# A change to a kernel

A Trainium2 kernel in raw Bass. Each change is traced through the code before it is run; then its result is given, and at the end why.

## The inputs

From the reference program:

~~~python
D_MODEL = 1024
BATCH = 1
SEQ = 256
DEPTH = 2
N_META = 16
BLOCK = 128
PAD = BLOCK - N_META
ROPE_THETA = 10000.0
NORM_EPS = 1e-6
MASK_VALUE = -1e30
MLA_HEADS = 8
MLA_Q_LORA = 256
MLA_KV_LORA = 128
MLA_NOPE = 64
MLA_ROPE = 32
MLA_V = 64
MLA_QK = MLA_NOPE + MLA_ROPE
SB_HEADS = 8
SB_HEAD_DIM = 64
DIFF_HEADS = 4
DIFF_HEAD_DIM = 64
DIFF_V_DIM = 2 * DIFF_HEAD_DIM
N_BRANCHES = 3
MLA_OUT = MLA_HEADS * MLA_V
SB_OUT = SB_HEADS * SB_HEAD_DIM
DIFF_QK = DIFF_HEADS * 2 * DIFF_HEAD_DIM
DIFF_OUT = DIFF_HEADS * DIFF_V_DIM
BRANCH_WIDTH = MLA_OUT + SB_OUT + DIFF_OUT
D_FF = 4 * D_MODEL
IN_SIZES = (MLA_Q_LORA, MLA_KV_LORA, MLA_ROPE,
            SB_OUT, SB_OUT, SB_OUT,
            DIFF_QK, DIFF_QK, DIFF_OUT,
            N_BRANCHES * D_MODEL)
IN_COLS = sum(IN_SIZES)
GRID_W = 64
CTX_LEN = 256
N_MIXERS = 4
MIX_RET, MIX_NAT, MIX_POOL, MIX_SWA = 0, 1, 2, 3
N_RET = len(range(MIX_RET, DEPTH, N_MIXERS))
N_NAT = len(range(MIX_NAT, DEPTH, N_MIXERS))
def setup_inputs(seed=0):
    out = dict(first_inputs(seed))
    for name, value in second_inputs(seed + 1).items():
        if name != "x":
            out[name + "_2"] = value
    return out
def setup_inputs(seed=0):
    import zlib
    import numpy as np
    out = dict(_drawn_inputs(seed))
    spreads = {}
    factors = {'ln1_g': 2.728,
     'mla_cq_norm_g': 8.0,
     'mla_ckv_norm_g': 8.0,
     'mla_q_norm_g': 8.0,
     'mla_k_norm_g': 8.0,
     'diff_q_norm_g': 5.307,
     'diff_k_norm_g': 5.942,
     'diff_lambda': 3.595,
     'diff_out_norm_g': 5.27,
     'gate_b': 8.0,
     'b_mod_2': 8.0,
     'norm_g_2': 8.0,
     'ret_gn_g_2': 8.0,
     'nat_rpb_2': 64.0,
     'final_norm_g_2': 8.575}
    for name, (base, spread) in spreads.items():
        noise = np.random.default_rng([zlib.crc32(name.encode()), seed]).standard_normal(out[name].shape)
        drawn = base * np.exp(spread * noise) if base else spread * noise
        out[name] = jnp.asarray(drawn.astype(out[name].dtype))
    for name, factor in factors.items():
        out[name] = (out[name] * factor).astype(out[name].dtype)
    return out
~~~

## The kernel

This version passes the check below. Parts that the changes do not touch are left out, as marked.

~~~python
from contextlib import ExitStack, contextmanager
import math
import numpy as np
import concourse.bass as bass
from concourse import mybir
F32 = mybir.dt.float32
F32R = mybir.dt.float32r
ACT = mybir.ActivationFunctionType
ALU = mybir.AluOpType
AX = mybir.AxisListType.X
P = 128
D = 1024
NC = D // P
NX, NM, NCTX = 256, 16, 256
T1 = NX + NM
T2 = NX + NCTX
DEPTH = 2
FF1 = 4096 // P
FF2 = 2816 // P
# ... lines 20 to 22 left out
RH, RQK, RV = 4, 256, 512
NH, GW = 16, 64
# ... lines 25 to 28 left out
RAW, AHEAD, BANKS = 4, 3, 4
MODT = 9 * NC
# ... lines 31 to 42 left out
R_COS, R_SIN, R_A, R_B, R_F, R_G = 0, 256, 512, 1024, 1536, 2048
# ... lines 44 to 51 left out
P_DEC = P_GN + RH * RV // P
P_FG = P_DEC + 2 * RH
# ... lines 54 to 62 stand in the diff
assert UNIT_FILLS + len(SPREAD_FILL) == 16
UNIT_LAG = 2
# ... lines 65 to 69 left out
def parts(n, cuts):
    at = (0,) + cuts + (n,)
    return [(a, b - a) for a, b in zip(at, at[1:])]
# ... lines 73 to 78 left out
        self.static, self.reg, self.per, self.entry = 0, None, 0, 0
    def add(self, n=1):
        self.static += n
# ... lines 82 to 84 left out
    def slot(self, n, ahead=0):
        assert self.reg is None or self.per % n == 0
        return (self.static + ahead) % n
    def round(self, n):
        s = self.static // n
        return s if self.reg is None or not self.per else self.reg * (self.per // n) + s
# ... lines 91 to 93 left out
        self.panel, self.split, self.tile = Count(), Count(), Count()
        self.seen = {}
    def count(self, sem):
        return self.seen.setdefault(sem.name, Count())
    def take(self, sem, n=1, lag=0):
        c = self.count(sem)
        c.add(n)
        if c.reg is not None or c.static > lag:
            self.eng.wait_ge(sem, c.value(lag))
    def settle(self, sem):
        c = self.count(sem)
        if c.reg is not None or c.static:
            self.eng.wait_ge(sem, c.value())
# ... lines 107 to 119 left out
def build_program(nc, t):
    ctx = ExitStack()
    with ctx:
# ... lines 123 to 133 left out
        xhi, xlo = sb("xhi", NC * T2, F32R), sb("xlo", NC * T2, F32R)
# ... lines 135 to 139 left out
        sq = sb("sq", 2 * T2)
        tmp = sb("tmp", 2 * T2)
# ... lines 142 to 147 left out
        sm = sb("small", 64)
# ... lines 149 to 152 left out
        def ar(name, at, floats, dt=F32):
            assert at + floats <= AW, (name, at + floats)
            return nc.alloc_sbuf_tensor_at(name, [P, floats], dt, offset=arena0 + 4 * at)
# ... lines 156 to 181 left out
        ghi, glo = ar("ghi", 0, FF2 * T2, F32R), ar("glo", FF2 * T2, FF2 * T2, F32R)
        qk2 = ar("qk2", 0, RH * 4 * T2)
        v2 = ar("v2", 8192, 4 * RH * RV)
# ... lines 185 to 190 stand in the diff
        vn = ar("vn", 6144, 4 * D)
        nhi, nlo = ar("nhi", 10240, 8 * NX, F32R), ar("nlo", 12288, 8 * NX, F32R)
# ... lines 193 to 198 left out
        def bank(b, lo=0, hi=512, p0=0, p1=P):
            return ps[p0:p1, b * 512 + lo:b * 512 + hi]
# ... lines 201 to 203 left out
        bank_free = [sem(f"bank_evacuated{i}") for i in range(BANKS)]
        const_in, tables_in, small_in, up_in, ctx_in, rtab_in, out_in, bias_made = (
            sem(n) for n in ("constants_landed", "tables_landed", "x_landed", "mla_up_weights_landed", "context_landed", "retention_tables_landed", "output_stored", "bias_by_column_stored"))
        hi_split, lo_split, panel_done, tile_done, mod_done = (
            sem(n) for n in ("weights_hi_split", "weights_lo_split", "panel_products_done", "tile_inside_panel_done", "mod_panel_products_done"))
        eps_set, silu_c, mod2_ready, mod_step = (sem(n) for n in ("eps_set", "silu_c_ready", "gains_and_gates_ready", "modulation_steps"))
        acc_ready, sc_used, gate_ready = sem("squares_accumulated"), sem("attention_scores_masked"), sem("gates_ready")
# ... lines 211 to 213 left out
        part_d, part_hi, part_lo = (sem(n) for n in ("hidden_ready", "hidden_hi_ready", "hidden_lo_ready"))
# ... lines 215 to 225 left out
        dk_e, rope_ready, r_arg, r_e, r_s, r_p, r_o, r_mu, r_cen, r_sq, r_var, r_rs, r_gn = (
            sem("retention_" + n) for n in ("decay_exp", "rope", "decay_exponents", "decays", "scores", "decayed_scores", "out", "out_sums", "centred", "squares", "square_sums", "roots", "normed"))
        n_s, n_mx, n_e, n_p, n_t, n_pt, n_o, n_hi, n_lo = (
            sem("neighbour_" + n) for n in ("scores", "biased_and_row_maxima", "exps", "probs", "transposed", "transposed_copied", "out", "out_hi", "out_lo"))
        wide_free = sem("wide_tiles_evacuated")
# ... lines 231 to 235 left out
        def wait_tiles(lane):
            for b in range(BANKS):
                k = (lane.tile.static - b + BANKS - 1) // BANKS
                if k > 0:
                    lane.eng.wait_ge(bank_free[b], k)
# ... lines 241 to 271 left out
        def _(pool):
# ... lines 273 to 276 left out
            def mod_group(g, last=False):
# ... lines 278 to 288 left out
                for q in range(4):
# ... lines 290 to 308 left out
                    if q < 2 or not last:
                        pool.wait_ge(mod_step, g * MS + steps)
                        at = g * 4 + (q + 2)
                        src = t["mod"][at, :, :] if isinstance(at, int) else t["mod"][bass.ds(at, 1), :, :].rearrange("a p n -> p (a n)")
                        pool.dma_start(modraw[:, s * PW:(s + 1) * PW], src).then_inc(mod_landed[s], 16)
# ... lines 314 to 326 stand in the diff
            for hh in range(NH):
                if hh >= 4:
                    pool.wait_ge(n_mx, 4 * (hh // 2 - 1))
# ... lines 330 to 336 left out
        def _(pe):
            lane = Lane(pe)
            ones, ident = con[:, C_ONES:C_ONES + P], con[:, C_ID:C_ID + P]
            def three(out, w_hi, w_lo, x_hi, x_lo, start, stop):
                pe.matmul(out, w_hi, x_hi, start=start, stop=False)
                pe.matmul(out, w_hi, x_lo, start=False, stop=False)
                return pe.matmul(out, w_lo, x_hi, start=False, stop=stop)
            def panel():
                s = lane.panel.slot(RAW)
                lane.panel.add()
                pe.wait_ge(lo_split, lane.panel.value())
                return (lambda u, n=P: whi[:, s * PW + u * P:s * PW + u * P + n],
                        lambda u, n=P: wlo[:, s * PW + u * P:s * PW + u * P + n])
            def new_bank():
                b, r = lane.tile.slot(BANKS), lane.tile.round(BANKS)
                if not isinstance(r, int) or r > 0:
                    pe.wait_ge(bank_free[b], r)
                lane.tile.add()
                return b
            def mod_group():
                b = new_bank()
                lane.take(mod_step, MS)
                for j in range(4):
                    for s in range(2):
# ... lines 361 to 369 stand in the diff
                    wh, wl = pans[j]
# ... lines 371 to 379 stand in the diff
                    tiles_run(count, x_hi, x_lo, T, w, first and i == 0)
# ... lines 381 to 397 stand in the diff
                        for _ in range(4):
                            one()
                for _ in range(rest):
                    one()
            def feature(T):
                b = new_bank()
                wh, wl = panel()
                for k in range(NC):
                    last = three(bank(b, 0, T), wh(k), wl(k), xhi[:, k * T1:k * T1 + T], xlo[:, k * T1:k * T1 + T], k == 0, k == NC - 1)
                last.then_inc(panel_done, 1)
            def token_quarter(banks, q, tok, w):
                wh, wl = panel()
# ... lines 410 to 417 left out
                last.then_inc(panel_done, 1)
            def token_tiles(groups, tok, w):
                for _ in range(groups):
                    banks = [new_bank() for _ in tok]
                    for q in range(4):
                        token_quarter(banks, q, tok, w)
            def stats_first(T):
# ... lines 425 to 440 stand in the diff
                    b = new_bank()
                    for k in range(K):
                        if m == 0 and ready is not None and k in (0, K - 2, K - 1):
                            lane.take(ready, 1 if k else K - 2)
                        if u == 0:
                            wh, wl = panel()
                        last = three(bank(b, 0, T), wh(u), wl(u), x_hi[:, k * w:k * w + T], x_lo[:, k * w:k * w + T], k == 0, k == K - 1)
                        u = (u + 1) % 8
                        if u == 0:
                            last.then_inc(panel_done, 1)
                        elif k == K - 1:
                            last.then_inc(tile_done, 1)
                        if k == K // 2 and m == NC - 1 and norm:
                            stats_first(norm)
# ... lines 455 to 461 stand in the diff
                    z = C_ROW + 31 - c // 2
                    last = pe.matmul(bank(4, 0, T1, 0, 2), con[:, z:z + 2], sq[:, c * T1:(c + 1) * T1], start=(c == 0), stop=(c == 2))
# ... lines 464 to 547 left out
            stats_last(T1)
            pe.wait_ge(tables_in, 16)
# ... lines 550 to 556 stand in the diff
                feature(T1)
                low_rank_roots()
# ... lines 559 to 653 left out
                def branch(mp, br):
                    wh, wl = panel()
# ... lines 656 to 667 left out
                for hh in range(DH):
                    pe.matmul(bank(4 + hh, 0, T1), ident[0:DH, hh:hh + 1].broadcast_to([DH, P]), rs[0:DH, 0:T1], start=True, stop=True).then_inc(do_b, 1)
                branch(0, 1)
                for mp, br in BRANCH_ORDER[2:]:
                    if (mp, br) == (0, 2):
                        lane.take(olo_ready, DH)
                    branch(mp, br)
# ... lines 675 to 691 stand in the diff
                            q = (r * 4 + kk) * T2
                            k = (r * 4 + 2 + kk) * T2
# ... lines 694 to 729 stand in the diff
                token_tiles(1, tok, T2)
# ... lines 731 to 733 left out
                def nat_scores(g):
                    c, tt = divmod(g, 2)
                    for j in range(2):
                        p0 = 64 * j
                        pe.matmul(bank(g % 2 * 2 + j), qn[p0:p0 + 64, c * NX + tt * P:c * NX + (tt + 1) * P], kn[p0:p0 + 64, c * T2:(c + 1) * T2], start=True, stop=True).then_inc(n_s, 1)
                def nat_values(g):
                    c, tt = divmod(g, 2)
                    pe.wait_ge(n_pt, 2 * g + 2)
                    if tt == 0 and c >= 2:
                        pe.wait_ge(n_lo, c - 1)
                    for i in range(4):
                        for j in range(2):
                            v = i * D + (2 * c + j) * 64
                            last = pe.matmul(bank(6 + c % 2, tt * P, (tt + 1) * P, 64 * j, 64 * j + 64), vn[:, v:v + 64], npt[:, j * 512 + i * P:j * 512 + (i + 1) * P], start=(i == 0), stop=(i == 3))
                    last.then_inc(n_o, 1)
# ... lines 749 to 754 stand in the diff
                        if g:
# ... lines 756 to 758 left out
                            last = pe.transpose(bank(4 + j, i * P, (i + 1) * P), nsc[:, a + i * P:a + (i + 1) * P], ident)
# ... lines 760 to 770 stand in the diff
            lane = Lane(act)
            def split():
                if lane.split.reg is None and lane.split.static >= n_panels:
                    return
                s = lane.split.slot(RAW)
                act.wait_ge(landed[s], (lane.split.round(RAW) + 1) * 16)
                act.activation(whi[:, s * PW:(s + 1) * PW], raw[:, s * PW:(s + 1) * PW], ACT.Copy).then_inc(hi_split, 1)
                lane.split.add()
            def next_panel(before=None):
                lane.panel.add()
                act.wait_ge(panel_done, lane.panel.value())
                if before:
                    before()
                split()
            def panels(n, body=None, extra=(), tiles_each=1, first=0):
# ... lines 786 to 798 left out
            def col(tens, i, w, n):
                return tens[:, i * w:i * w + n] if isinstance(i, int) else tens[:, bass.ds(i * w, n)]
# ... lines 801 to 842 left out
            act.activation(cs[:, :], par[:, P_C:P_C + 2 * NC], ACT.Silu).then_inc(silu_c, 1)
            def load_up(layer):
                act.dma_start(wuq[:, :], t["wuq"][layer, :, :]).then_inc(up_in, 16)
                act.dma_start(wukv[:, :], t["wukv"][layer, :, :]).then_inc(up_in, 16)
            load_up(0)
            for _ in range(AHEAD):
# ... lines 849 to 855 stand in the diff
                first = lane.tile.static
                panels(3)
                for i in range(3):
                    wait_tile(lane, first + i)
                act.activation(sq[:, 0:3 * T1], cqkv[:, :], ACT.Square).then_inc(low_sq, 1)
# ... lines 861 to 864 left out
                act.activation(rs[0:2, 0:T1], bank(4, 0, T1, 0, 2), ACT.Sqrt, bias=eps[0:2, 0:1], scale=con[0:2, C_RS2:C_RS2 + 1]).then_inc(low_rs, 1)
# ... lines 866 to 1077 left out
            def shifts(layer, j, T):
                def of(c):
                    at = layer * 2 * MODT + ((j * 3) * NC + c) * 2
# ... lines 1081 to 1087 stand in the diff
                    act.activation(tmp[:, (b // 2) * T2:(b // 2) * T2 + T], bank(b, 0, T), ACT.Silu).then_inc(bank_free[b], 1)
                    lane.tile.add()
# ... lines 1090 to 1092 left out
                    act.activation(col(ghi, i, T2, T), sq[:, (b // 2) * T2:(b // 2) * T2 + T], ACT.Copy).then_inc(part_hi, 1)
# ... lines 1094 to 1098 left out
                residual(FF2, T, norm_, mod_after)
            def block2():
# ... lines 1101 to 1107 stand in the diff
                def qk_copy(i0):
                    def body(i):
                        b = lane.tile.slot(BANKS)
                        hd, c = divmod(i, 2)
                        act.activation(qk2[:, (hd * 4 + i0 + c) * T2:(hd * 4 + i0 + c + 1) * T2], bank(b), ACT.Copy, scale=1.0 if i0 == 0 else RQK ** -0.5).then_inc(bank_free[b], 1)
                    return body
                for i0 in (0, 2):
                    for i in range(8):
                        lane.tile.add(i0 * 4 + i in MOD_TILES_R)
# ... lines 1117 to 1122 stand in the diff
                    def evacuate():
# ... lines 1124 to 1139 stand in the diff
                    for c in range(4):
                        b = lane.tile.slot(BANKS)
                        lane.take(r_o)
                        act.activation(qk2[:, (r * 4 + c) * T2:(r * 4 + c + 1) * T2], bank(b), ACT.Copy).then_inc(bank_free[b], 1)
                        lane.tile.add()
                    for c in range(4):
# ... lines 1146 to 1169 stand in the diff
                    b = lane.tile.slot(BANKS)
                    act.activation(col(qn, i, NX, NX), bank(b, 0, NX), ACT.Copy, scale=64 ** -0.5).then_inc(bank_free[b], 1)
                panels(8, q_copy)
                def k_copy(i):
                    b = lane.tile.slot(BANKS)
                    act.activation(col(kn, i, T2, T2), bank(b), ACT.Copy).then_inc(bank_free[b], 1)
# ... lines 1176 to 1178 left out
                def evacuate():
                    for tt in range(4):
                        b = lane.tile.slot(BANKS)
                        if tt % 2 == 0:
                            act.activation(vn[:, tt * D:tt * D + 512], bank(b), ACT.Copy).then_inc(bank_free[b], 1)
                        lane.tile.add()
# ... lines 1185 to 1218 left out
        def _(dve):
# ... lines 1220 to 1223 left out
            def split():
                if lane.split.reg is None and lane.split.static >= n_panels:
                    return
                s = lane.split.slot(RAW)
                lane.split.add()
                dve.wait_ge(hi_split, lane.split.value())
                dve.tensor_tensor(wlo[:, s * PW:(s + 1) * PW], raw[:, s * PW:(s + 1) * PW], whi[:, s * PW:(s + 1) * PW].bitcast(F32), ALU.subtract).then_inc(lo_split, 1)
            def next_panel(before=None):
                lane.panel.add()
                dve.wait_ge(panel_done, lane.panel.value())
                if before:
                    before()
                split()
            def panels(n, body=None, extra=(), tiles_each=1, first=0, before=None):
                def one(i):
                    next_panel(before and (lambda: before(i)))
                    if body:
                        body(i)
                    lane.tile.add(tiles_each)
# ... lines 1243 to 1249 left out
            def col(tens, i, w, n):
                return tens[:, i * w:i * w + n] if isinstance(i, int) else tens[:, bass.ds(i * w, n)]
            def own(b):
                dve.wait_ge(bank_free[b], lane.tile.round(BANKS) + 1)
# ... lines 1254 to 1340 left out
            def copy(dst, b, scale=None, p0=0, p1=P, n=T1):
                if scale is None:
                    dve.tensor_copy(dst, bank(b, 0, n, p0, p1)).then_inc(bank_free[b], 1)
                else:
                    dve.tensor_scalar(dst, bank(b, 0, n, p0, p1), scale, None, ALU.mult).then_inc(bank_free[b], 1)
# ... lines 1346 to 1353 left out
            dve.wait_ge(const_in, 32)
            dve.wait_ge(tables_in, 16)
# ... lines 1356 to 1362 stand in the diff
                    b = lane.tile.slot(BANKS)
                    if i < 3:
                        copy(cqkv[:, i * T1:(i + 1) * T1], b)
                    elif i == 3:
                        copy(krope[64:96, :], b, None, 64, 96)
                        wait_tile(lane, lane.tile.static)
                        dve.tensor_copy(km[64:96, :].rearrange("p (h n) -> p h n", h=MH), krope[64:96, :].unsqueeze(1).broadcast_to([32, MH, T1])).then_inc(kr_ready, 1)
# ... lines 1370 to 1621 left out
            def mod_at(layer, j, kind):
                return layer * 2 * MODT + (j * 3 + kind) * NC * 2
            def gains2(layer, j, T):
                at = (layer * 3 + j) * NC * 2
                return lambda c: [(s * NX, NX, gsc[:, at + 2 * c + s:at + 2 * c + s + 1]) for s in range(T // NX)]
            def shifts(layer, j, T):
                at = mod_at(layer, j, 0)
                return lambda c: [(s * NX, NX, modv[:, at + 2 * c + s:at + 2 * c + s + 1]) for s in range(T // NX)]
            def add2(layer, j):
                at = mod_at(layer, j, 2)
                def update(m, b, T):
                    for s in range(T // NX):
                        x = h[:, m * T2 + s * NX:m * T2 + (s + 1) * NX]
                        last = dve.scalar_tensor_tensor(x, bank(b, s * NX, (s + 1) * NX), modv[:, at + 2 * m + s:at + 2 * m + s + 1], x, ALU.mult, ALU.add)
# ... lines 1636 to 1642 stand in the diff
                    v, w_ = tmp[:, (a // 2) * T2:(a // 2) * T2 + T], sq[:, (a // 2) * T2:(a // 2) * T2 + T]
# ... lines 1644 to 1646 left out
                    def gated():
                        lane.settle(part_lo)
                        dve.tensor_tensor(w_, v, bank(b, 0, T), ALU.mult).then_inc(bank_free[b], 1)
# ... lines 1650 to 1664 left out
            def block2():
                def modulations(layer, js):
                    for j in js:
# ... lines 1668 to 1670 left out
                        dst = gsc[:, 2 * at:2 * at + 2 * NC].rearrange("p (c s) -> p c s", s=2)
                        last = dve.scalar_tensor_tensor(dst, modv[:, sc:sc + 2 * NC].rearrange("p (c s) -> p c s", s=2), 1.0, g3, ALU.add, ALU.mult)
                        if j != 1:
# ... lines 1674 to 1683 stand in the diff
                step(dve.reciprocal(sm[:, 16:24], sm[:, 16:24]))
# ... lines 1685 to 1693 left out
                for i in range(16):
                    if i in MOD_TILES_R:
                        mod_tiles()
# ... lines 1697 to 1715 stand in the diff
                    t1, t2_ = two(tmp[:, 0:512]), two(tmp[:, 512:1024])
                    dve.tensor_tensor(t1, x2, si, ALU.mult).then_inc(dstep, 1)
                    dve.tensor_tensor(t2_, x1, si, ALU.mult).then_inc(dstep, 1)
                    lane.take(dstep, 2)
                    dve.tensor_tensor(x1, x1, co, ALU.mult).then_inc(dstep, 1)
                    dve.tensor_tensor(x2, x2, co, ALU.mult).then_inc(dstep, 1)
# ... lines 1722 to 1732 stand in the diff
                    lane.take(r_s)
                    for i in range(3):
                        last = dve.tensor_tensor(prb[:, i * 512:(i + 1) * 512], bank(4 + i), dec[:, (i % 2) * 512:(i % 2) * 512 + 512], ALU.mult)
                    last.then_inc(r_p, 1)
# ... lines 1737 to 1743 stand in the diff
                    o_ = lambda c: qk2[:, (r * 4 + c) * T2:(r * 4 + c + 1) * T2]
                    for c in range(4):
# ... lines 1746 to 1751 stand in the diff
                    for c in range(4):
# ... lines 1753 to 1778 stand in the diff
                for _ in range(3):
                    next_panel()
                def evacuate():
                    for tt in range(4):
                        b = lane.tile.slot(BANKS)
                        if tt % 2:
                            copy(vn[:, tt * D:tt * D + 512], b, None, 0, P, 512)
                        lane.tile.add()
# ... lines 1787 to 1794 left out
                def nat_biased(g):
                    c, tt = divmod(g, 2)
# ... lines 1797 to 1885 left out
    col = np.arange(P) % GW
# ... lines 1887 to 1902 left out
        cut = np.cumsum([0, 256, 128, 32, 512, 512, 512, 512, 512, 512, 3 * D])
        cq, ckv, kr, sq_, sk_, sv_, dq_, dk_, dv_, gt = (w[:, cut[i]:cut[i + 1]] for i in range(10))
        rope = np.zeros((D, P), np.float32)
# ... lines 1906 to 1911 left out
    def swiglu(l, i):
        w = a["ffn_w_in_2"][l, i].reshape(D, 2, FF2, P).transpose(0, 2, 1, 3).reshape(D, -1)
        return [feature_tiles(w), feature_tiles(a["ffn_w_out_2"][l, i])]
# ... lines 1915 to 1952 left out
    rpb = np.zeros((NH, 15, 127), np.float32)
# ... lines 1954 to 1957 left out
        "mod": np.concatenate([value_tiles(a["w_mod_2"][l]) for l in range(DEPTH)]),
# ... lines 1959 to 1969 left out
    t["skew"] = nc.dram_tensor("bias_by_column", (NH, 15, GW, 127), F32, kind="Internal").ap()
# ... lines 1971 to 1975 left out
~~~

## The check

Each version is built for the chip and then run in the instruction-level simulator with its race detector on. The run must end, and the outputs must be finite and agree with the reference within bounds. A version can fail by a data race, a semaphore race, a deadlock, NaN or inf, wrong values, a read of memory that it has not written, or a refusal by the build. The simulator fills memory that was never written with NaN and refuses most reads of bytes that still belong to an earlier tile.

## Change 1, to the kernel above

~~~diff
--- before.py
+++ after.py
@@ -54,9 +54,10 @@
 P_N = P_FG + NC
 QT = ((0, 128), (128, 128), (256, 16))
 MOD_UNIT, MOD_STICK, MOD_BRANCH = (6,), (0, 6), (1,)
-MOD_FF, MOD_FF2, MOD_RET, MOD_FF3 = (1, 6), (1, 6), (1, 6), (1,)
-MOD_TILES, MOD_TILES2, MOD_TILES_R, MOD_TILES_G = (20,), (12, 24, 36), (8,), (8,)
-assert DEPTH * 9 + 3 * 3 + 1 + 1 + 2 * 2 + 2 + 1 == DEPTH * MODT // 4
+MOD_FF, MOD_FF2, MOD_RET = (2,), (3,), (2,)
+MOD_TILES, MOD_TILES2, MOD_TILES_R, MOD_CORE = (20,), (12, 24, 36), (11,), (1,)
+assert DEPTH * 9 + 3 * 4 + 5 + 1 == DEPTH * MODT // 4
+FIRST = 3
 UP_FILL = (3, 7, 11, 15)
 UNIT_FILL = tuple(u for u in range(1, 22) if u % 2)
 UNIT_FILLS, SPREAD_FILL = len(UNIT_FILL) + 1, (4, 9, 14, 19)
@@ -185,6 +186,7 @@
         rtab = ar("rtab", 16384, R_N)
         dec = ar("dec", 19072, 4 * 256)
         prb = ar("prb", 20096, 6 * 256)
+        gated = ar("gated", 20096 + 6 * 256, 512)
         rlo = ar("rlo", 0, 16 * T2, F32R)
         rhi = ar("rhi", 8192, 16 * T2, F32R)
         qn, kn = ar("qn", 0, 8 * NX), ar("kn", 2048, 8 * T2)
@@ -314,13 +316,12 @@
                 assert steps == MS
             n_groups = DEPTH * MODT // 4
             mod_group(0)
-            for g in range(1, 1 + n_groups // 3):
+            for g in range(1, n_groups - 1):
                 mod_group(g)
-            for hh in range(NH):
-                pool.dma_start(t["skew"][hh, :, :, :],
-                               t["rpb"][hh, :, :].unsqueeze(1).broadcast_to([15, GW, 127])).then_inc(bias_made, 16)
-            for g in range(1 + n_groups // 3, n_groups - 1):
-                mod_group(g)
+                hh = g - (n_groups - 1 - NH)
+                if hh >= 0:
+                    pool.dma_start(t["skew"][hh, :, :, :],
+                                   t["rpb"][hh, :, :].unsqueeze(1).broadcast_to([15, GW, 127])).then_inc(bias_made, 16)
             mod_group(n_groups - 1, last=True)
             pool.wait_ge(bias_made, 16 * NH)
             pool.wait_ge(rs_ready, 2 * DEPTH + 5)
@@ -361,9 +362,9 @@
                         last = pe.matmul(bank(b, 2 * j + s, 2 * j + s + 1), macc[:, s * 512 + j * P:s * 512 + (j + 1) * P], ones[:, 0:1], start=True, stop=True)
                 last.then_inc(mod_done, 1)
             def first_tiles(T, w):
-                banks = [new_bank(), new_bank()]
-                pans = [panel(), panel()]
-                order = [(k, j) for k in range(NC - 2) for j in range(2)] + [(k, j) for j in range(2) for k in (NC - 2, NC - 1)]
+                banks = [new_bank() for _ in range(FIRST)]
+                pans = [panel() for _ in range(FIRST)]
+                order = [(k, j) for k in range(NC - 2) for j in range(FIRST)] + [(k, j) for j in range(FIRST) for k in (NC - 2, NC - 1)]
                 for k, j in order:
                     if j == 0:
                         lane.take(nlo_ready)
@@ -371,9 +372,7 @@
                     last = three(bank(banks[j], 0, T), wh(k), wl(k), xhi[:, k * w:k * w + T], xlo[:, k * w:k * w + T], k == 0, k == NC - 1)
                     if k == NC - 1:
                         last.then_inc(panel_done, 1)
-            def tiles(n, x_hi, x_lo, T, w, first=False, mod_at=(), mod_first=False):
-                if mod_first:
-                    mod_group()
+            def tiles(n, x_hi, x_lo, T, w, first=False, mod_at=()):
                 for i, (_, count) in enumerate(parts(n, mod_at)):
                     if i:
                         mod_group()
@@ -381,17 +380,13 @@
             def tiles_run(n, x_hi, x_lo, T, w, first):
                 if first:
                     first_tiles(T, w)
-                    n -= 2
+                    n -= FIRST
                 def one():
                     b = new_bank()
                     wh, wl = panel()
                     for k in range(NC):
                         last = three(bank(b, 0, T), wh(k), wl(k), x_hi[:, k * w:k * w + T], x_lo[:, k * w:k * w + T], k == 0, k == NC - 1)
                     last.then_inc(panel_done, 1)
-                if lane.tile.static < BANKS:
-                    for _ in range(4):
-                        one()
-                    n -= 4
                 trips, rest = divmod(n, 4)
                 if trips:
                     with lane.loop(trips, [(lane.panel, 4), (lane.tile, 4)]):
@@ -425,16 +420,18 @@
                 lane.take(acc_ready, NC - 2)
                 for i, c0 in enumerate(NORM_TILES[T]):
                     pe.matmul(bank(6, i, i + 1), tmp[:, c0:c0 + P], ones[:, 0:1], start=(i == 0), stop=False)
-            def stats_last(T):
+            def stats_last(T, mod=False):
                 lane.take(sq_ready, NC)
                 for i, c0 in enumerate(NORM_TILES[T]):
                     last = pe.matmul(bank(6, i, i + 1), sq[:, T2 + c0:T2 + c0 + P], ones[:, 0:1], start=False, stop=(i == len(NORM_TILES[T]) - 1))
                 last.then_inc(stat_done, 1)
+                if mod:
+                    mod_group()
                 for i, c0 in enumerate(NORM_TILES[T]):
                     lane.take(diag_ready)
                     last = pe.matmul(bank(5, c0, c0 + P), ones, sq[:, i * P:(i + 1) * P], start=True, stop=True)
                 last.then_inc(rs_spread, 1)
-            def residual_tiles(K, x_hi, x_lo, T, w, norm=None, mod_after=(), ready=None):
+            def residual_tiles(K, x_hi, x_lo, T, w, norm=None, mod_after=(), ready=None, mod_last=True):
                 norm = T if norm is None else norm
                 u = 0
                 for m in range(NC):
@@ -455,7 +452,7 @@
                     if m in mod_after:
                         mod_group()
                 if norm:
-                    stats_last(norm)
+                    stats_last(norm, mod_last)
             def low_rank_sums():
                 lane.take(low_sq)
                 for c in range(3):
@@ -550,7 +547,7 @@
             for layer in range(DEPTH):
                 T = width1(layer)
                 first_tiles(T1, T1)
-                for _ in range(3):
+                for _ in range(5 - FIRST):
                     feature(T1)
                 low_rank_sums()
                 feature(T1)
@@ -675,17 +672,19 @@
                     if br == 2 and mp in MOD_BRANCH:
                         mod_group()
                 residual_tiles(NC, mhi, mlo, T, T1, ready=part_lo)
-                tiles(FF1, xhi, xlo, T, T1, first=True, mod_at=MOD_TILES, mod_first=True)
+                tiles(FF1, xhi, xlo, T, T1, first=True, mod_at=MOD_TILES)
                 residual_tiles(FF1, fhi, flo, T, T1, norm=T1 if layer < DEPTH - 1 else T2, mod_after=MOD_FF, ready=part_lo)
-            def swiglu_pe(T, norm=None, mod=False, mod_after=()):
+            def swiglu_pe(T, norm=None, mod=False, mod_after=(), mod_last=True):
                 tiles(2 * FF2, xhi, xlo, T, T2, first=True, mod_at=MOD_TILES2 if mod else ())
-                residual_tiles(FF2, ghi, glo, T, T2, norm=norm, mod_after=mod_after, ready=part_lo)
+                residual_tiles(FF2, ghi, glo, T, T2, norm=norm, mod_after=mod_after, ready=part_lo, mod_last=mod_last)
             def block2():
                 swiglu_pe(T2, mod=True, mod_after=MOD_FF2)
                 tiles(16, xhi, xlo, T2, T2, first=True, mod_at=MOD_TILES_R)
-                token_tiles(4, [(i * P, P) for i in range(4)], T2)
-                wait_tiles(lane)
-                lane.take(rope_ready, RH)
+                tok = [(i * P, P) for i in range(4)]
+                token_tiles(1, tok, T2)
+                for q in range(4):
+                    token_quarter((4, 5, 6, 7), q, tok, T2)
+                token_tiles(1, tok, T2)
                 def ret_scores(r):
                     for i, (kt, q0) in enumerate(((0, 0), (1, 0), (2, 0), (3, 0), (2, NX), (3, NX))):
                         for kk in range(2):
@@ -694,36 +693,49 @@
                             last = pe.matmul(bank(4 + i // 2, (i % 2) * 256, (i % 2) * 256 + 256), qk2[:, k + kt * P:k + (kt + 1) * P],
                                              qk2[:, q + q0:q + q0 + NX], start=(kk == 0), stop=(kk == 1))
                     last.then_inc(r_s, 1)
+                def gate_panel():
+                    b = new_bank()
+                    wh, wl = panel()
+                    for k in range(NC):
+                        last = three(bank(b), wh(k), wl(k), xhi[:, k * T2:(k + 1) * T2], xlo[:, k * T2:(k + 1) * T2], k == 0, k == NC - 1)
+                    last.then_inc(panel_done, 1)
+                lane.take(wide_free, 4)
+                lane.take(rope_ready)
                 ret_scores(0)
+                token_tiles(1, tok, T2)
+                wait_tiles(lane)
+                lane.take(rope_ready, RH - 1)
                 for r in range(RH):
                     lane.take(r_p)
                     for c in range(4):
                         b = new_bank()
-                        v = r * RV + c * P
+                        v = r * 2048 + c * P
                         for i in range(4):
-                            pe.matmul(bank(b, 0, 256), v2[:, i * 2048 + v:i * 2048 + v + P], prb[:, i * 256:(i + 1) * 256], start=(i == 0), stop=(i == 3))
+                            pe.matmul(bank(b, 0, 256), v2[:, v + i * 512:v + i * 512 + P], prb[:, i * 256:(i + 1) * 256], start=(i == 0), stop=(i == 3))
                         for i in (2, 3):
-                            last = pe.matmul(bank(b, 256, 512), v2[:, i * 2048 + v:i * 2048 + v + P], prb[:, (i + 2) * 256:(i + 3) * 256], start=(i == 2), stop=(i == 3))
+                            last = pe.matmul(bank(b, 256, 512), v2[:, v + i * 512:v + i * 512 + P], prb[:, (i + 2) * 256:(i + 3) * 256], start=(i == 2), stop=(i == 3))
                         last.then_inc(r_o, 1)
                     if r + 1 < RH:
                         ret_scores(r + 1)
-                    wait_tiles(lane)
                     if r:
                         pe.wait_ge(r_rs, r)
+                    wait_tiles(lane)
                     for c in range(4):
                         last = pe.matmul(bank(7), ones, qk2[:, (r * 4 + c) * T2:(r * 4 + c + 1) * T2], start=(c == 0), stop=(c == 3))
                     last.then_inc(r_mu, 1)
+                    gate_panel()
+                    lane.take(r_cen, 4)
                     for c in range(4):
                         lane.take(r_sq)
-                        if c == 0:
-                            lane.take(r_cen, 4)
                         last = pe.matmul(bank(7), ones, sq[:, (c % 2) * T2:(c % 2) * T2 + T2], start=(c == 0), stop=(c == 3))
                         last.then_inc(r_var, 1)
-                lane.take(r_gn, RH)
-                tiles(16, xhi, xlo, T2, T2, mod_at=MOD_TILES_G)
+                    for _ in range(3):
+                        gate_panel()
+                    if r in MOD_CORE:
+                        mod_group()
                 residual_tiles(16, rhi, rlo, T2, T2, mod_after=MOD_RET, ready=part_lo)
                 swiglu_pe(T2, mod=True, mod_after=MOD_FF2)
-                swiglu_pe(T2, mod=True, mod_after=MOD_FF3)
+                swiglu_pe(T2, mod=True, mod_after=MOD_FF2, mod_last=False)
                 tiles(8, xhi, xlo, NX, T2, first=True)
                 tiles(8, xhi, xlo, T2, T2)
                 tok = [(i * P, P) for i in range(4)]
@@ -749,6 +761,8 @@
                 nat_scores(0)
                 nat_scores(1)
                 lane.take(wide_free, 4)
+                pe.wait_ge(n_mx, 2)
+                nat_scores(2)
                 for g in range(NH):
                     for j in range(2):
                         pe.wait_ge(n_p, 2 * g + j + 1)
@@ -760,11 +774,12 @@
                         last.then_inc(n_t, 1)
                     if g:
                         nat_values(g - 1)
-                    if g + 2 < NH:
-                        nat_scores(g + 2)
+                    if g + 3 < NH:
+                        pe.wait_ge(n_mx, 2 * g + 4)
+                        nat_scores(g + 3)
                 nat_values(NH - 1)
-                residual_tiles(8, nhi, nlo, NX, NX, ready=n_lo)
-                swiglu_pe(NX)
+                residual_tiles(8, nhi, nlo, NX, NX, mod_last=False, ready=n_lo)
+                swiglu_pe(NX, mod_last=False)
             block2()
         @block.scalar
         def _(act):
@@ -849,7 +864,7 @@
                 split()
             act.wait_ge(tables_in, 16)
             for layer in range(DEPTH):
-                norm(T1)
+                norm(T1, mod=layer > 0)
                 if layer == DEPTH - 1:
                     act.dma_start(h[:, :].rearrange("p (c n) -> p c n", c=NC)[:, :, NX:T2], t["ctx"]).then_inc(ctx_in, 16)
                 T = width1(layer)
@@ -1081,7 +1096,7 @@
                     return [(s * NX, NX, modv[:, at + s:at + s + 1]) for s in range(T // NX)]
                 return of
             def swiglu(layer, j, T, norm_=None, mod=False, mod_after=()):
-                norm(T, shifts(layer, j, T), then=ACT.Silu)
+                norm(T, shifts(layer, j, T), mod, then=ACT.Silu)
                 def pair(i):
                     next_panel()
                     b = lane.tile.slot(BANKS)
@@ -1101,7 +1116,7 @@
                 lane.take(mod2_ready)
                 swiglu(0, 0, T2, None, True, MOD_FF2)
                 act.dma_start(rtab[:, :], t["rtab"]).then_inc(rtab_in, 16)
-                norm(T2, shifts(0, 1, T2))
+                norm(T2, shifts(0, 1, T2), True)
                 act.activation(sm[:, 0:8], par[:, P_DEC:P_DEC + 2 * RH], ACT.Abs).then_inc(astep, 1)
                 lane.take(astep)
                 act.activation(sm[:, 8:16], sm[:, 0:8], ACT.Exp, scale=-1.0).then_inc(dk_e, 1)
@@ -1117,6 +1132,11 @@
                         next_panel()
                         qk_copy(i0)(i)
                         lane.tile.add()
+                def decay(r):
+                    lane.take(r_arg)
+                    act.activation(dec[:, 0:512], dec[:, 0:512], ACT.Exp)
+                    act.activation(dec[:, 512:1024], rtab[:, R_F:R_F + 512], ACT.Exp, scale=sm[:, 32 + r:33 + r])
+                    act.activation(tmp[:, 0:512], rtab[:, R_G:R_G + 512], ACT.Exp, scale=sm[:, 36 + r:37 + r]).then_inc(r_e, 1)
                 for g in range(4):
                     for _ in range(3):
                         next_panel()
@@ -1124,16 +1144,24 @@
                         for tt in range(4):
                             b = lane.tile.slot(BANKS)
                             if tt % 2 == 0:
-                                act.activation(v2[:, tt * 2048 + g * 512:tt * 2048 + (g + 1) * 512], bank(b), ACT.Copy).then_inc(bank_free[b], 1)
-                            lane.tile.add()
+                                dst = v2[:, g * 2048 + tt * 512:g * 2048 + (tt + 1) * 512]
+                                if g == 1:
+                                    act.activation(dst, bank(4 + tt), ACT.Copy).then_inc(wide_free, 1)
+                                else:
+                                    act.activation(dst, bank(b), ACT.Copy).then_inc(bank_free[b], 1)
+                            lane.tile.add(g != 1)
                     next_panel(evacuate)
-                act.wait_ge(rtab_in, 16)
-                def decay(r):
-                    lane.take(r_arg)
-                    act.activation(dec[:, 0:512], dec[:, 0:512], ACT.Exp)
-                    act.activation(dec[:, 512:1024], rtab[:, R_F:R_F + 512], ACT.Exp, scale=sm[:, 32 + r:33 + r])
-                    act.activation(tmp[:, 0:512], rtab[:, R_G:R_G + 512], ACT.Exp, scale=sm[:, 36 + r:37 + r]).then_inc(r_e, 1)
-                decay(0)
+                    if g == 2:
+                        act.wait_ge(rtab_in, 16)
+                        decay(0)
+                def gate_in(i, func):
+                    next_panel()
+                    b = lane.tile.slot(BANKS)
+                    act.activation(v2[:, i * T2:(i + 1) * T2], bank(b), func).then_inc(bank_free[b], 1)
+                    lane.tile.add()
+                def gated_hi(i):
+                    lane.take(part_d)
+                    act.activation(rhi[:, i * T2:(i + 1) * T2], gated[:, :], ACT.Copy).then_inc(part_hi, 1)
                 for r in range(RH):
                     if r + 1 < RH:
                         decay(r + 1)
@@ -1146,24 +1174,25 @@
                         lane.take(r_cen)
                         lane.take(r_var, lag=2)
                         act.activation(sq[:, (c % 2) * T2:(c % 2) * T2 + T2], qk2[:, (r * 4 + c) * T2:(r * 4 + c + 1) * T2], ACT.Square).then_inc(r_sq, 1)
+                    gate_in(r * 4, ACT.Copy)
                     act.wait_ge(r_var, 4 * (r + 1))
                     act.activation(rs[:, :], bank(7), ACT.Sqrt, bias=eps[:, 0:1], scale=1.0 / RV).then_inc(r_rs, 1)
+                    act.preload_act_table(ACT.Silu)
+                    wait_tiles(lane)
+                    g0 = v2[:, r * 4 * T2:(r * 4 + 1) * T2]
+                    act.activation(g0, g0, ACT.Silu).then_inc(gate_ready, 1)
+                    for c in range(1, 4):
+                        gate_in(r * 4 + c, ACT.Silu)
+                        gated_hi(r * 4 + c - 1)
+                    gated_hi(r * 4 + 3)
+                    lane.tile.add(r in MOD_CORE)
                     if r + 2 < RH:
                         act.preload_act_table(ACT.Exp)
-                lane.take(r_gn, RH)
-                def silu_gate(i):
-                    b = lane.tile.slot(BANKS)
-                    act.activation(tmp[:, (b % 2) * T2:(b % 2) * T2 + T2], bank(b), ACT.Silu).then_inc(bank_free[b], 1)
-                    lane.take(part_d)
-                    act.activation(col(rhi, i, T2, T2), sq[:, (b % 2) * T2:(b % 2) * T2 + T2], ACT.Copy).then_inc(part_hi, 1)
-                act.preload_act_table(ACT.Silu)
-                for i, (at, n) in enumerate(parts(16, MOD_TILES_G)):
-                    lane.tile.add(i > 0)
-                    panels(n, silu_gate, extra=((part_d, 1),), first=at)
                 residual(16, T2, mod_after=MOD_RET)
+                lane.take(mod2_ready)
                 swiglu(0, 2, T2, mod=True, mod_after=MOD_FF2)
                 lane.take(mod2_ready)
-                swiglu(1, 0, T2, mod=True, mod_after=MOD_FF3)
+                swiglu(1, 0, T2, mod=True, mod_after=MOD_FF2)
                 act.dma_start(rtab[:, :], t["rtab"]).then_inc(rtab_in, 16)
                 norm(T2, shifts(1, 1, T2))
                 def q_copy(i):
@@ -1356,7 +1385,7 @@
             for layer in range(DEPTH):
                 L = layer * PL
                 g1 = lambda c: [(0, T1, par[:, L + P_LN1 + c:L + P_LN1 + c + 1])]
-                norm(T1, g1, T1)
+                norm(T1, g1, T1, mod=layer > 0)
                 T = width1(layer)
                 for i in range(8):
                     next_panel()
@@ -1636,7 +1665,7 @@
                     last.then_inc(bank_free[b], 1)
                 return update
             def swiglu(layer, j, T, norm_=None, mod=False, mod_after=()):
-                norm(T, gains2(layer, j, T), T2, shifts(layer, j, T))
+                norm(T, gains2(layer, j, T), T2, shifts(layer, j, T), mod)
                 def pair(i):
                     next_panel()
                     a = lane.tile.slot(BANKS)
@@ -1674,10 +1703,10 @@
                             last = dve.tensor_scalar(modv[:, ga:ga + 2 * NC], modv[:, ga:ga + 2 * NC], 0.5, None, ALU.mult)
                     last.then_inc(mod2_ready, 1)
                     lane.take(mod2_ready)
-                modulations(0, (0, 1, 2))
+                modulations(0, (0, 1))
                 dve.wait_ge(ctx_in, 16)
                 swiglu(0, 0, T2, None, True, MOD_FF2)
-                norm(T2, gains2(0, 1, T2), T2, shifts(0, 1, T2))
+                norm(T2, gains2(0, 1, T2), T2, shifts(0, 1, T2), True)
                 dc = par[:, P_DEC:P_DEC + 2 * RH]
                 lane.take(dk_e)
                 step(dve.tensor_scalar(sm[:, 16:24], sm[:, 8:16], 2.0, None, ALU.add))
@@ -1697,19 +1726,8 @@
                     next_panel()
                     lane.tile.add()
                 dve.wait_ge(rtab_in, 16)
-                for g in range(4):
-                    for _ in range(3):
-                        next_panel()
-                    def evacuate():
-                        for tt in range(4):
-                            b = lane.tile.slot(BANKS)
-                            if tt % 2:
-                                copy(v2[:, tt * 2048 + g * 512:tt * 2048 + (g + 1) * 512], b, None, 0, P, 512)
-                            lane.tile.add()
-                    next_panel(evacuate)
-                    if g == 0:
-                        wait_tiles(lane)
-                    hd = qk2[:, g * 4 * T2:(g + 1) * 4 * T2].rearrange("p (a b n) -> p a b n", a=2, b=2)
+                def rope(hd):
+                    hd = qk2[:, hd * 4 * T2:(hd + 1) * 4 * T2].rearrange("p (a b n) -> p a b n", a=2, b=2)
                     x1, x2 = hd[:, :, 0, 0:NX], hd[:, :, 1, 0:NX]
                     co = rtab[:, R_COS:R_COS + NX].unsqueeze(1).broadcast_to([P, 2, NX])
                     si = rtab[:, R_SIN:R_SIN + NX].unsqueeze(1).broadcast_to([P, 2, NX])
@@ -1722,11 +1740,10 @@
                     lane.take(dstep, 2)
                     dve.tensor_tensor(x1, x1, t1, ALU.subtract)
                     dve.tensor_tensor(x2, x2, t2_, ALU.add).then_inc(rope_ready, 1)
-                lane.take(rope_ready, RH)
+                    lane.take(rope_ready)
                 def decay_args(r):
                     step(dve.tensor_scalar(dec[:, 0:512], rtab[:, R_B:R_B + 512], sm[:, 36 + r:37 + r], None, ALU.mult))
                     dve.scalar_tensor_tensor(dec[:, 0:512], rtab[:, R_A:R_A + 512], sm[:, 32 + r:33 + r], dec[:, 0:512], ALU.mult, ALU.add).then_inc(r_arg, 1)
-                decay_args(0)
                 def decayed(r):
                     lane.take(r_e)
                     step(dve.tensor_tensor(dec[:, 512:1024], dec[:, 512:1024], tmp[:, 0:512], ALU.add))
@@ -1737,7 +1754,33 @@
                     lane.take(r_p)
                     if r + 1 < RH:
                         decay_args(r + 1)
-                decayed(0)
+                for g in range(4):
+                    for q in range(3):
+                        next_panel()
+                        if g == 3 and q == 0:
+                            decayed(0)
+                    def evacuate():
+                        for tt in range(4):
+                            b = lane.tile.slot(BANKS)
+                            if tt % 2:
+                                dst = v2[:, g * 2048 + tt * 512:g * 2048 + (tt + 1) * 512]
+                                if g == 1:
+                                    dve.tensor_copy(dst, bank(4 + tt)).then_inc(wide_free, 1)
+                                else:
+                                    copy(dst, b, None, 0, P, 512)
+                            lane.tile.add(g != 1)
+                    next_panel(evacuate)
+                    if g == 0:
+                        wait_tiles(lane)
+                        rope(0)
+                        rope(1)
+                    elif g < 3:
+                        rope(g + 1)
+                    if g == 2:
+                        decay_args(0)
+                def ahead():
+                    lane.panel.add()
+                    split()
                 for r in range(RH):
                     lane.tile.add(4)
                     lane.take(r_mu)
@@ -1746,6 +1789,7 @@
                         dve.scalar_tensor_tensor(o_(c), bank(7), -1.0 / RV, o_(c), ALU.mult, ALU.add).then_inc(r_cen, 1)
                     if r + 1 < RH:
                         decayed(r + 1)
+                    ahead()
                     lane.take(r_rs)
                     lane.take(r_cen, 4)
                     step(dve.reciprocal(rs[:, :], rs[:, :]))
@@ -1753,26 +1797,31 @@
                         g = P_GN + r * 4 + c
                         last = dve.scalar_tensor_tensor(o_(c), o_(c), par[:, g:g + 1], rs[:, :], ALU.mult, ALU.mult)
                     last.then_inc(r_gn, 1)
-                lane.take(r_gn, RH)
-                def gated(i):
-                    b = lane.tile.slot(BANKS)
-                    v, w_ = tmp[:, (b % 2) * T2:(b % 2) * T2 + T2], sq[:, (b % 2) * T2:(b % 2) * T2 + T2]
-                    dve.wait_ge(bank_free[b], lane.tile.round(BANKS) + 1)
-                    lane.settle(part_lo)
-                    dve.tensor_tensor(w_, v, col(qk2, i, T2, T2), ALU.mult).then_inc(part_d, 1)
-                    lane.take(part_hi)
-                    dve.tensor_tensor(col(rlo, i, T2, T2), w_, col(rhi, i, T2, T2).bitcast(F32), ALU.subtract).then_inc(part_lo, 1)
-                    lane.count(part_lo).add()
-                for i, (at, n) in enumerate(parts(16, MOD_TILES_G)):
-                    if i:
+                    lane.take(r_gn)
+                    for c in range(4):
+                        i = r * 4 + c
+                        if c:
+                            b = lane.tile.slot(BANKS)
+                            own(b)
+                        else:
+                            lane.take(gate_ready)
+                        lane.tile.add()
+                        lane.settle(part_lo)
+                        dve.tensor_tensor(gated[:, :], v2[:, i * T2:(i + 1) * T2], o_(c), ALU.mult).then_inc(part_d, 1)
+                        if c < 3:
+                            ahead()
+                        lane.take(part_hi)
+                        dve.tensor_tensor(rlo[:, i * T2:(i + 1) * T2], gated[:, :], rhi[:, i * T2:(i + 1) * T2].bitcast(F32), ALU.subtract).then_inc(part_lo, 1)
+                        lane.count(part_lo).add()
+                    if r in MOD_CORE:
                         mod_tiles()
-                    panels(n, gated, extra=((part_hi, 1), (part_lo, 1)), first=at)
                 lane.settle(part_lo)
                 residual(16, T2, add2(0, 1), mod_after=MOD_RET)
                 wait_tiles(lane)
+                modulations(0, (2,))
                 swiglu(0, 2, T2, mod=True, mod_after=MOD_FF2)
                 modulations(1, (0, 1))
-                swiglu(1, 0, T2, mod=True, mod_after=MOD_FF3)
+                swiglu(1, 0, T2, mod=True, mod_after=MOD_FF2)
                 modulations(1, (2,))
                 norm(T2, gains2(1, 1, T2), T2, shifts(1, 1, T2))
                 panels(16)
~~~

### Trace

1. Inventory, in diff order.
- Constants: mod positions move, `FIRST = 3`, and the assert becomes 18+12+5+1.
- Arena: `gated` is added at float 21632, 512 long.
- Pool: the eight skew DMAs are spread over the groups.
- PE `first_tiles`: three banks and three panels. The `mod_first` argument and the `static < BANKS` block go.
- `stats_last`: a mod group sits between `stat_done` and the diagonals.
- Retention on PE: V group 1 goes to banks 4 to 7, scores(0) comes before group 3, v2 becomes head-major, and gate panels enter the head loop.
- Neighbour attention: scores run three ahead, behind `n_mx`.
- ACT and DVE: matching `norm(mod)` arguments, `decay`, `gate_in`, `gated_hi`, `rope`, `ahead`, and split `modulations`.

2. Do the mod groups add up to 36? The first block's changed part gives, per layer, first residual stats 1, MOD_TILES 1, MOD_FF 1 and stats 1, so 4. The old version had 1+1+2 = 4. The assert puts 9 per layer, so 18 before `block2`, the last of them consumed inside the norm of swiglu(0,0). After that, swiglu(0,0) adds 3+1+1 (23), MOD_TILES_R 1 (24), MOD_CORE 1 (25), MOD_RET plus stats 2 (27), swiglu(0,2) adds 5 (32), and swiglu(1,0) with `mod_last=False` adds 4 (36). The count agrees. The changed ACT and DVE norms carry mod where `stats_last` has it: layer>0, swiglu(0,0), the norm of (0,1), swiglu(0,2) and swiglu(1,0). None follows swiglu(1,0), the neighbour residual or the last swiglu.

3. Is modv complete when `modulations` reads it? (0,(0,1)) needs at most 12 groups and 17 are done. (0,(2,)) needs 18 and now comes after the retention residual, at 26. (1,(0,1)) needs at most 30 and 31 are done. (1,(2,)) needs all 36. Group 36 is taken after m=3 in swiglu(1,0), and m=7 reuses its bank, so PE's `bank_free` wait and a later product semaphore order that evacuation before DVE continues. `mod2_ready` is incremented once per call, and the ACT takes 1, 2 and 3 match calls 1, 2 and 3.

4. Can three first panels be had at once? `AHEAD` is 3: with all earlier panels done, panels k, k+1 and k+2 are split before any new `panel_done`. `order` gives j==0 for k=0..5 and then k=6,7, so there are eight `nlo_ready` takes. MOD_TILES_R first part 11-3 = 8 is two trips; 20-3 = 17 is four trips and one left; 12-3 = 9 is two and one; 8-3 = 5 is one and one. No count goes negative. `5 - FIRST` keeps five panels before `low_rank_sums`.

5. Mod group inside `stats_last`: its bank is one of 0 to 3, while sums use 6 and the spread uses 5. It waits for pool steps and for an old bank to be evacuated, neither of which needs the diagonals. The DVE norm's evacuation place is left out; it waits for a product issued before the diagonals, which cannot create a new cycle.

6. Skew: g runs 1..34 and `hh = g - 27`, so g=27..34 gives hh 0..7, eight transfers, and `bias_made` reaches 128 as waited. The final group 35 follows.

7. V group 1 in banks 4 to 7. ACT copies 4 and 6, DVE copies 5 and 7, each with `wide_free`, total 4. PE takes 4 before scores(0) writes 4 to 6. The neighbour take becomes 8, since the count is cumulative, and the increments also total 8. `lane.tile.add(g != 1)` keeps the ring equal to PE's `new_bank` calls. Bank 5's earlier readers precede `nlo_ready`.

8. Scores(0) read head 0 after `rope_ready` 1. The qk copies by ACT were waited through the four `new_bank` calls of V group 0. rope(1) reuses tmp after `lane.take(rope_ready)`. `decay_args(0)` follows rope(3), so ACT's write of tmp in decay(0) follows every rope read by `r_arg`. DVE's decayed(0), placed in group 3 after the first panel, waits `r_e` (ACT issues decay(0) after its group 2 split) and `r_s` (PE issued it before group 3). Neither needs a later DVE split, so no cycle forms.

9. Head loop, r=0. PE: four outputs, scores(1), `wait_tiles`, sums in bank 7, gate panel p0, then `take(r_cen, 4)`. ACT: decay(1), copies, squares, gate 0 after `panel_done` p0. DVE: centring, decayed(1), `ahead()`. `ahead` does not wait `panel_done`; is wlo safe? Its `hi_split` wait needs ACT's split, which ACT issued after waiting that same `panel_done`, so PE's reads are ordered. ACT and DVE each make four splits per head, as PE takes four panels.

10. Aliasing. Gate tile i lands at v2 float i*512, with i = r*4+c, exactly head r's values in the new layout; PE's value products precede those gate panels. rhi shares v2's offset 8192 and tile size, and `gated_hi` writes after `part_d`, when DVE has read the gate. rlo shares qk2, and its write comes after `take(part_hi)`, hence after the read of `o_(c)`. `gated` is rewritten only after `settle(part_lo)`. It ends at 22144, below the 22528 that glo already needs.

11. Gate 0 is rewritten in place after ACT's `wait_tiles`, and DVE takes `gate_ready`. Gates 1 to 3 use `own(b)`: the DVE tile is 4+1 on, the same slot as ACT. At r=1 the mod group shifts all three lanes by one. `gate_ready` existed before; its former users are left out, so a mismatch in DVE's count cannot be shown. A sigmoid on ACT read by DVE would fit.

12. r=3: no decay and no next scores. `part_lo` gains 16, PE takes 14+1+1. The removed `r_gn` waits on PE and ACT are replaced by `part_lo` and `part_d`, both after DVE's own take.

13. Neighbour scores: scores(g+3) reuse the banks of g+1 and wait `n_mx >= 2g+4`, that is the maxima of scores up to g+1. The first, scores(2), waits 2. The last is g=4, waiting 12. The banks are safe. But scores(g+2) once came after the transposes of g, which read `nsc`. Does `nat_biased(g+2)` now overwrite that slot early? That depends on DVE's waits and the depth of `nsc`, both left out. If DVE copies transposed tiles of g, or waits `n_t`, before it, the order holds.

14. Weighing: every printed count, bank and alias closes. The riskiest visible access is gated_hi's write over v2, closed by `lane.take(part_d)`. What remains open is the ordering of `nsc` after the scores moved ahead, a possible data race, and the reused `gate_ready`. The forecast is a pass with that reservation.

Verdict before the run: it passes the check (chance of passing: 66 in 100).

### Result

The version passed the check. It also gave the right result on a Trainium2 chip.

## Why change 1 passed

A near version deadlocked:

~~~text
DeadlockException: Deadlock detected!
simulate(): machine quiescent with 60 timeline(s) still parked — deadlock:
  core 0 I-17113: parked on SemWait { wait: SyncWait { sync_type: semaphore, id: 130, ant_name: Some("modulation_steps"), wait_mode: sem_ge_imm, wait_value: Some(1110), wait_reg: None }, receive_overhead_ns: 29 }
  core 0 I-22191: parked on SemWait { wait: SyncWait { sync_type: semaphore, id: 140, ant_name: Some("normed_ready"), wait_mode: sem_ge_imm, wait_value: Some(73), wait_reg: None }, receive_overhead_ns: 8 }
[cut]
~~~

From that version to this one:

~~~diff
--- before.py
+++ after.py
@@ -762,4 +762,6 @@
                 nat_scores(1)
                 lane.take(wide_free, 4)
+                pe.wait_ge(n_mx, 2)
+                nat_scores(2)
                 for g in range(NH):
                     for j in range(2):
@@ -773,8 +775,9 @@
                     if g:
                         nat_values(g - 1)
-                    if g + 2 < NH:
-                        nat_scores(g + 2)
+                    if g + 3 < NH:
+                        pe.wait_ge(n_mx, 2 * g + 4)
+                        nat_scores(g + 3)
                 nat_values(NH - 1)
-                residual_tiles(8, nhi, nlo, NX, NX, ready=n_lo)
+                residual_tiles(8, nhi, nlo, NX, NX, mod_last=False, ready=n_lo)
                 swiglu_pe(NX, mod_last=False)
             block2()
~~~

The easiest place to break is the count of modulation groups. `stats_last` can now run `mod_group()`, and each one does `lane.take(mod_step, MS)`. The supply is fixed by `n_groups = DEPTH * MODT // 4`, which is 36. The PE takes 18 in the first block, 5 in the first swiglu, 1 for `MOD_TILES_R`, 1 for `MOD_CORE`, 2 around the retention residual, 5 in the second swiglu and 4 in the third: 36.

Every later norm must therefore take none. `residual_tiles` has the default `mod_last=True`, so the neighbour residual needs its explicit `mod_last=False`. The near version lacked that argument in `residual_tiles(8, nhi, nlo, NX, NX, ready=n_lo)`.

Its message shows a wait on `modulation_steps` for 1110. That is 37 × 30, so it fits a 37th group at 30 steps each. `MS` itself is not printed; 30 is inferred. 36 groups give only 1080, so the wait could never be met. The instruction parked on `normed_ready` likely stalls behind the stuck PE; the message does not name the pair.

The rule comes from the code and the message: a cumulative wait may not exceed the increments that are ever issued. No skill page is needed beyond that an unsatisfiable wait hangs.

The trace in hindsight. Step 2 decided it: it counts 36 groups and states that none follows "the neighbour residual". That is the line the near version lacked.

False steps from NH, which the code sets in `NH, GW = 16, 64`:
- Step 1, "the eight skew DMAs": there are sixteen.
- Step 6, "`hh = g - 27`, so g=27..34 gives hh 0..7, eight transfers, and `bias_made` reaches 128": it is g - 19, g=19..34, hh 0..15, sixteen transfers, 256.
- Step 13, "The last is g=4, waiting 12": it is g=12, waiting 28.

The order of `nsc` (step 13), DVE's count of `gate_ready` (step 11) and the place of the mod evacuation (step 5) rested on left-out lines. The pass leaves no race or deadlock shown there, and the chip result was right.

To carry over. When a helper gains a default that consumes from a fixed supply, list every call that inherits the default and compare the total taken with the total the producer issues; here 36 groups, and one inherited default made 37.
